# A change to a kernel

A Trainium2 kernel in raw Bass. Each change is traced through the code before it is run; then its result is given, and at the end why.

## The inputs

From the reference program:

~~~python
D_MODEL = 1024
BATCH = 1
SEQ = 256
DEPTH = 2
MIX_WIDTH = D_MODEL
GDN_HEADS = 4
GDN_HEAD_DIM = 128
GDN_WIDTH = GDN_HEADS * GDN_HEAD_DIM
GDN_CONV = 4
GDN_CHUNK = 64
NSA_HEADS = 8
NSA_KV_HEADS = 2
NSA_HEAD_DIM = 64
NSA_WIDTH = NSA_HEADS * NSA_HEAD_DIM
NSA_KV_WIDTH = NSA_KV_HEADS * NSA_HEAD_DIM
CMP_LEN = 32
CMP_STRIDE = 16
CMP_HIDDEN = 2 * NSA_HEAD_DIM
SEL_BLOCK = 64
N_SELECT = 16
WINDOW = 512
Q_BLOCK = 128
ROPE_THETA = 500000.0
ROT_DIM = NSA_HEAD_DIM // 4
D_FF = 2816
N_ADA = 9
NORM_EPS = 1e-6
IN_SIZES = (3 * GDN_WIDTH, GDN_WIDTH, GDN_HEADS, GDN_HEADS,
            NSA_WIDTH, NSA_KV_WIDTH, NSA_KV_WIDTH, NSA_KV_WIDTH,
            NSA_KV_WIDTH, NSA_KV_WIDTH, NSA_KV_WIDTH, 3 * NSA_HEADS)
IN_WIDTH = sum(IN_SIZES)
N_MIXERS = 2
N_META = 16
BLOCK = 128
EPS = 1e-6
NEG_INF = -1e30
FOX_HEADS = 16
FOX_HEAD_DIM = D_MODEL // FOX_HEADS
FOX_IN = 3 * D_MODEL + FOX_HEADS
FOX_FORGET_BIAS = 2.0
HG_HEADS = 8
HG_KEY_DIM = 128
N_GROUPS = 4
TOP_K = 2
def setup_inputs(seed=0):
    out = dict(first_inputs(seed))
    for name, value in second_inputs(seed + 1).items():
        if name != "x":
            out[name + "_2"] = value
    return out
def setup_inputs(seed=0):
    import zlib
    import numpy as np
    out = dict(_drawn_inputs(seed))
    spreads = {}
    factors = {'norm_g': 2.789,
     'gdn_norm_g': 5.031,
     'cmp_pe_k': 4.696,
     'nsa_norm_g': 4.081,
     'fox_norm_2': 3.613,
     'fox_b_f_2': 2.75,
     'fox_q_norm_2': 4.021,
     'fox_k_norm_2': 7.068,
     'hg_norm_2': 3.996,
     'hg_b_f_2': 64.0,
     'hg_lb_logits_2': 2.976,
     'hg_o_norm_2': 14.468,
     'moe_b_grp_2': 23.765,
     'moe_b_rt_2': 16.221,
     'moe_norm_2': 6.003}
    for name, (base, spread) in spreads.items():
        noise = np.random.default_rng([zlib.crc32(name.encode()), seed]).standard_normal(out[name].shape)
        drawn = base * np.exp(spread * noise) if base else spread * noise
        out[name] = jnp.asarray(drawn.astype(out[name].dtype))
    for name, factor in factors.items():
        out[name] = (out[name] * factor).astype(out[name].dtype)
    return out
~~~

## The kernel

This version passes the check below. Parts that the changes do not touch are left out, as marked.

~~~python
from contextlib import ExitStack
import numpy as np
import concourse.bass as bass
from concourse import mybir
P = 128
D = 1024
KC = D // P
T1 = 256
META = 16
T2 = T1 + META
DEPTH = 2
NADA = 9 * D // P
# ... lines 13 to 15 left out
NE = 32
# ... lines 17 to 19 left out
FOXH, FOXD = 16, 64
HGH = 8
NCMP = 15
ROT = 16
LEVELS = 7
RING = 8
COLS = 256
SLAB = KC * COLS
NEG = -1e30
KT2 = ((0, META), (META, P), (META + P, P))
# ... lines 30 to 32 left out
HI_RING = 6
# ... lines 34 to 38 left out
def layout(items):
    at, out = 0, {}
    for name, width in items:
        out[name] = (at, width)
# ... lines 43 to 49 stand in the diff
                    ("kg", 1), ("hg_g", KC), ("hg_bf", KC), ("hg_lb", 2 * KC), ("hg_og", 1),
                    ("moe_g", 2 * KC), ("a_log", DEPTH * GH), ("dt", DEPTH * GH), ("moe_b", DEPTH * 36),
                    ("fox_bf_row", FOXH), ("w2k", DEPTH * 64), ("w2v", DEPTH * 64), ("pek", DEPTH * 16),
                    ("pev", DEPTH * 16), ("wf", KC * FOXH), ("wr", DEPTH * KC * 36)])
# ... lines 54 to 60 left out
    for at, layer, first in (((0, 0), 0, ADA_PART), ((0, 1), 1, 0), ((1, 0), 1, ADA_PART)):
# ... lines 62 to 71 left out
    for st in stages:
# ... lines 73 to 97 left out
                out += [("edown", st[1], e, h, "pe") for h in range(2)]
    return out
def nth_slab(st, slab, n):
# ... lines 101 to 106 stand in the diff
    for s in plan:
        if s[0] == "gate":
            out.append(("up_done", count["up_done"] + 2))
            continue
        if s[0] == "up":
            name, n = "up_done", 2
        elif s[0] == "eup":
            name, n = "xu", s[3]
            if n == 0:
                out.append((name, count[name] + 1))
# ... lines 117 to 122 stand in the diff
            name, n = ("ada_rows" if s[3] == "pe" else "ada_acc"), 1
            count["ada_acc"] += s[3] == "pe"
        else:
            name, n = "proj_done", slab_jobs(s)
        count[name] += n
# ... lines 128 to 132 left out
def stage_jobs(st):
    out = []
    if st[0] == "mix":
        out += [("qkv", c, c // 2, c % 2 * P, "act") for c in range(12)]
        out += [("z", c, 6 + c // 2, c % 2 * P, "act") for c in range(4)]
        out += [("nq", c, 8 + c // 2, c % 2 * P, "act") for c in range(4)]
        out += [("nk", 0, 10, 0, "act"), ("vc", 0, 10, P, "act")]
        for i, slab in ((1, 11), (2, 12)):
            out += [("nk", i, slab, 0, "act")] + [("vtok", (i - 1, t), slab, P, "dve") for t in range(2)]
        out += [("gba", t, 13, 0, "dve") for t in range(2)]
        out += [("cmp", c, 14 + c, 0, "act") for c in range(2)]
        out += [("out", c, 16 + c // 2, c % 2 * P, "dve") for c in range(KC)]
    elif st[0] == "fox":
        out += [("fq", c, c // 2, c % 2 * P, "dve") for c in range(2 * KC)]
        out += [("fv", (i, t), 8 + i, 0, "act") for i in range(4) for t in range(3)]
# ... lines 148 to 155 stand in the diff
    jobs, read, n = [], [], {"act": 0, "dve": 0}
    for st in stages:
        for j in stage_jobs(st):
            n[j[4]] += 1
            jobs.append(j)
# ... lines 161 to 166 left out
    for st in stages:
# ... lines 168 to 173 left out
        elif st[0] in ("mix", "fox", "hg"):
# ... lines 175 to 185 left out
def slab_array(s, a):
    k = s[0]
    part = lambda w, i, at=0: rows(w[:, at + i * COLS:at + (i + 1) * COLS], KC)
# ... lines 189 to 211 left out
    if k == "eup":
        w = a["moe_w_up_2"][s[1], s[2]][s[4] * 512:(s[4] + 1) * 512]
        return rows(np.concatenate([w[:, s[3] * STEP:(s[3] + 1) * STEP], w[:, 512 + s[3] * STEP:512 + (s[3] + 1) * STEP]],
                                   axis=1), 4)
# ... lines 216 to 239 left out
    return np.ascontiguousarray(np.concatenate([parts[n] for n in VEC], axis=1))
def const_pack():
# ... lines 242 to 245 left out
    rope = np.zeros((P, P))
    for p in range(P):
        if p % 64 < 8:
            rope[p + 8, p] = -1.0
        elif p % 64 < 16:
            rope[p - 8, p] = 1.0
    out["rope"] = rope
# ... lines 253 to 259 stand in the diff
    out["invf"] = np.where(d < ROT, inv, 0.0)[:, None]
    out["eps"] = np.full((P, 1), 1e-6)
    out["rev"] = np.broadcast_to(PER_GROUP - np.arange(PER_GROUP)[None], (P, PER_GROUP))
    out["sel"] = (r % 32 == 0)[:, None]
    out["iota"] = np.broadcast_to(np.arange(SLOTS)[None], (P, SLOTS))
    out["slot_id"] = r[:, None] % W + W * np.arange(NE)[None]
    return np.ascontiguousarray(np.concatenate([np.asarray(out[n], np.float32) for n in CONST], axis=1))
# ... lines 267 to 278 left out
class Marks:
# ... lines 280 to 286 left out
    def value(self, engine, key):
        return self.noted[engine][key] if self.noted else 1
def build(nc, ap, stages, marks):
    plan = slab_plan(stages)
    free = releases(plan)
    with ExitStack() as ctx:
        sb = lambda name, shape, dt=F32: ctx.enter_context(nc.sbuf_tensor(name, shape, dt))
# ... lines 294 to 303 left out
        sil = sb("sil", [P, 2, T2])
# ... lines 305 to 313 left out
        ps = ctx.enter_context(nc.psum_tensor("ps", [P, 8, 512], F32))
        col = lambda name, i=0, n=1: vec[:, VEC[name][0] + i:VEC[name][0] + i + n]
        cst = lambda name, i=0, n=P: const[:, CONST[name][0] + i:CONST[name][0] + i + n]
        ident, ones, upper = cst("ident"), cst("ones"), cst("upper")
        eps = cst("eps", 0, 1)
        def view(at, *shape, whole=arena):
            n = int(np.prod(shape))
            v = whole[:, at:at + n]
            if len(shape) == 1:
                return v
            names = "abcd"[:len(shape)]
            return v.rearrange(f"p ({' '.join(names)}) -> p {' '.join(names)}", **dict(zip(names, shape)))
# ... lines 326 to 346 left out
        def _(sp):
# ... lines 348 to 352 left out
            def load(i):
                if i >= RING:
                    name, value = free[i - RING]
                    sp.wait_ge(s[name], value)
# ... lines 357 to 360 left out
            name, value = x_written(stages)[-1]
            sp.wait_ge(s[name], value)
            sp.dma_start(ap["outT"].rearrange("p (k n) -> p k n", k=KC), x[:, :, META:T2]).then_inc(s["out_done"], 16)
            sp.wait_ge(s["out_done"], 16)
        def stepper(engine, l=None, path="sparse"):
            eng = {"pe": nc.tensor, "act": nc.scalar, "dve": nc.vector}[engine]
            name = (lambda e: e + "_step") if l is None else (lambda e: f"{path}_{e}{l}")
            def mark(ins, *key):
                marks.put(name(engine), key)
                ins.then_inc(s[name(engine)], 1)
            def await_(other, *key):
                eng.wait_ge(s[name(other)], marks.value(name(other), key))
            return mark, await_
        jobs, job_read = job_table(stages)
        written = x_written(stages)
        bank = lambda i, n=512: ps[:, i, 0:n]
# ... lines 377 to 380 left out
        VB, KBE, KD, DECT, LL, QE, TT, OT, NW, STATE, VN = (11300, 12324, 13348, 14372, 15396, 16420, 17444, 18468,
                                                           19492, 20004, 20516)
        ATT = DECT
        FQ, FK, FV, LF, CQ, NCUM = 0, 2176, 4352, 7424, 7568, 7616
        PB, PT, RTMP, STAT = (11300, 12388, 13924, 14500)
        OACC = 14600
# ... lines 387 to 397 left out
        before = lambda q, e: sum(j[4] == e for j in jobs[:job_at[q]])
        act_before = lambda q: before(q, "act")
# ... lines 400 to 405 left out
        def attn_operands(st, br, i, j):
# ... lines 407 to 412 left out
            if br == 0:
                vv = [[(0, NCMP, view(VCMP, 2, 64)[0:NCMP, e])] for e in range(2)]
                return nqk[:, j], view(KCMP, NCMP), vv, KT1, NCMP
            vals = view(VT, 2, 2, P)
            vv = [[(k0, kn, vals[0:kn, br - 1, t, 64 * e:64 * e + 64]) for t, (k0, kn) in enumerate(KT1[:i + 1])]
                  for e in range(2)]
            return nqk[:, j], nqk[:, 4 + br], vv, KT1, sum(KT1[i])
# ... lines 420 to 425 stand in the diff
                                                                        15520, 16032, 17056, 17600)
        HTLO = 18144
        LG, SEL, GOH, GCAND, GEXP, EL, ECAND, EL2, TOP1, TOP2 = (RT, RT + 108, RT + 236, RT + 248, RT + 260, RT + 272,
                                                                RT + 296, RT + 368, RT + 320, RT + 344)
        GMAX, GIDX, EMAX1, EIDX1, EMAX2, EIDX2, GSUM, PAIR, GDEN = (RT + 204 + 3 * i for i in range(9))
        POSQ, SLOT, SLQ, GATE = GBC, RT + 392, RT + 398, RT + 404
# ... lines 432 to 441 left out
        part = lambda at, *shape: view(at, *shape, whole=arena_parts)
# ... lines 443 to 477 left out
        def _(pe):
            trip = [None]
            def w(name, value, per_trip):
                pe.wait_ge(s[name], value if trip[0] is None else trip[0] * per_trip + value)
# ... lines 482 to 484 left out
            mark, await_ = stepper("pe")
            def run_jobs(q, st, lo, hi, slab, job, rhs=h, h_at=None, behind=False):
                n = T1 if st[0] == "mix" else T2
# ... lines 488 to 494 stand in the diff
                                pe.wait_ge(s["ada_col"], shares_before(q))
# ... lines 496 to 503 stand in the diff
                        pe_col = "pev" if idx else "pek"
                        for i2 in range(16):
                            nc.tensor.matmul(ps[:, b, 0:2 * NCMP], wt[:, i2, :], kc2[:, idx, :, 2 * i2:2 * i2 + 225:16],
                                             start=(i2 == 0), stop=(i2 == 15))
                        for i2 in range(16):
                            mm = nc.tensor.matmul(ps[:, b, 64:65], wt[:, i2, :], col(pe_col, st[1] * 16 + i2),
                                                  start=(i2 == 0), stop=(i2 == 15))
                    elif kind in ("vtok", "gba", "fv", "hv"):
                        t = idx if kind == "gba" else idx[1]
                        at, size = (KT1 if st[0] == "mix" else KT2)[t]
                        width = {"vtok": P, "gba": 32}.get(kind, COLS)
                        if kind == "gba":
                            wt = ring[:, nth_slab(st, slab, sl) % RING, 0:KC * 32].rearrange("p (k n) -> p k n", k=KC)
                        for k in range(KC):
                            mm = nc.tensor.matmul(ps[0:size, b, 0:width], rhs[:, k, at:at + size],
                                                  wt[:, k, c0:c0 + width], start=(k == 0), stop=(k == KC - 1))
                    else:
                        for k in range(KC):
                            if h_at and i == 0:
                                pe.wait_ge(s[h_at[0]], h_at[1] + k + 1)
                            mm = nc.tensor.matmul(bank(b, n), wt[:, k, c0:c0 + P], rhs[:, k, 0:n],
                                                  start=(k == 0), stop=(k == KC - 1))
                    mm.then_inc(s["proj_done"], 1)
                    if behind:
                        ss_behind(q + 1, idx)
            def gdn(q, l):
# ... lines 530 to 538 left out
                name, value = job_read[proj_end(q) - 1]
# ... lines 540 to 599 left out
                kbe, vb, kd = view(KBE, 8, P), view(VB, 8, P), view(KD, 8, P)
                nw, vn, st1, att, qe = view(NW, 4, P), hid_v, view(STATE, 4, P), view(ATT, 8, P), view(QE, 8, P)
                for t in range(2):
                    await_("dve", q, "u", LEVELS - 1, t)
# ... lines 604 to 638 left out
                    mm = nc.tensor.matmul(ps[:, 4 + j // 2, j % 2 * T1:j % 2 * T1 + T1], cst("rope"), nqk[:, j],
                                          start=True, stop=True)
                    if j % 2 or j == 6:
                        mark(mm, q, "rot", j // 2)
            def nsa_compressed(q, l):
                hc = view(HC, 2, 2 * NCMP)
                pe.wait_ge(s["proj_act"], act_before(q) + 26)
# ... lines 646 to 704 left out
            def turn_outputs(q, st):
# ... lines 706 to 708 left out
                for i, (at, qn) in enumerate(tiles):
                    for j in range(0, chunks, 4):
# ... lines 711 to 713 left out
                        for c in range(4):
                            src = view(OACC, len(tiles), chunks * P)[0:qn, i, (j + c) * P:(j + c + 1) * P]
# ... lines 716 to 727 left out
            def fox_forget(q):
# ... lines 729 to 735 left out
                lf = view(LF, 3, FOXH)
                await_("dve", q, "lf", 2)
                for t, (at, size) in enumerate(KT2):
                    for u in range(t + 1):
                        un = KT2[u][1]
                        m = (upper if u == t else ones)[0:un, 0:size]
                        mm = nc.tensor.matmul(ps[0:size, 4 + t, 0:FOXH], m, lf[0:un, u], start=(u == 0), stop=(u == t))
                    mark(mm, q, "cq", t)
                for t, (at, size) in enumerate(KT2):
                    for u in range(t + 1):
                        un = KT2[u][1]
# ... lines 747 to 776 stand in the diff
                            await_("dve", q, "hst", t - 1)
# ... lines 778 to 784 stand in the diff
                        await_("dve", q, "hst", t - 1)
                        await_("act", q, "ho", t - 1)
                    for i in range(HGH):
                        o = ps[:, 6 + i // 4, i % 4 * P:i % 4 * P + n]
                        mm = nc.tensor.matmul(o, hv[0:n, t, i * P:(i + 1) * P], sc[0:n, i, 0:n], start=True,
# ... lines 790 to 793 left out
                    if t < 2:
                        await_("act", q, "hkdt", t)
# ... lines 796 to 841 left out
            def slot_rows(q):
                await_("dve", q, "gates")
                for t, (at, size) in enumerate(KT2):
                    for v, c in enumerate((SLQ, SLQ + 1, GATE, GATE + 1)):
                        value = view(c + 2 * t, 1)[0:size].to_broadcast([size, P])
# ... lines 847 to 918 left out
            def route(q, l, h_at):
                wr = col("wr", l * KC * 36, KC * 36).rearrange("p (k n) -> p k n", k=KC)
                for k in range(KC):
                    pe.wait_ge(s["h_mul"], h_at + k + 1)
# ... lines 923 to 1049 left out
            def up_split(t, i, n, first=False, h_at=None):
                for f in range(2):
# ... lines 1052 to 1054 left out
                    for j in range(2):
# ... lines 1056 to 1059 left out
                        for k in range(KC):
                            if h_at is not None and f == 0 and j == 0:
                                pe.wait_ge(s["h_lo"], h_at + k + 1)
# ... lines 1063 to 1080 left out
            for q, st in enumerate(stages):
# ... lines 1082 to 1116 left out
                elif st[0] == "mix":
                    job = job_at[q]
                    run_jobs(q, st, 0, 30, slab, job, h_at=("h_ready", n_ready - KC))
                    pe.wait_ge(s["proj_act"], act_before(q) + 24)
# ... lines 1121 to 1138 left out
                elif st[0] == "fox":
# ... lines 1140 to 1143 left out
                    pe.wait_ge(s["proj_act"], act_before(q) + 12)
# ... lines 1145 to 1148 left out
                    turn_outputs(q, st)
                    await_("act", q, "y_att", 5)
                    run_jobs(q, st, 28, 36, slab, job, behind=True)
# ... lines 1152 to 1160 stand in the diff
                elif st[0] == "moe":
                    moe_pe(q, st[1], slab, n_mul - KC)
                    slab += 6 * NE
        @block.scalar
        def _(act):
            chain = [0]
            trip = [None]
            def w(name, value, per_trip):
                act.wait_ge(s[name], value if trip[0] is None else trip[0] * per_trip + value)
# ... lines 1170 to 1173 left out
            def split_hi(i):
                m = split_at[i]
                slab_here(act, i)
                if m >= HI_RING:
                    name, value = free[split_slabs[m - HI_RING]]
                    act.wait_ge(s[name], value)
                nc.scalar.copy(hi_slab(i), slab_view(i)).then_inc(s["w_hi"], 1)
            mark, await_ = stepper("act")
            def take(j):
                act.wait_ge(s["proj_done"], j + 1)
# ... lines 1184 to 1253 left out
            def nsa_blocks(q, l, job):
                kc2, nqk = view(KC2, 2, 2, T1), view(NQK, 7, T1)
                await_("dve", q, "roped", 2)
                act.wait_ge(s["proj_act"], act_before(q) + 22)
# ... lines 1258 to 1262 left out
            def attention(q, st):
# ... lines 1264 to 1266 left out
                scale = 0.125 if st[0] == "mix" else 1.0
# ... lines 1268 to 1277 left out
                def copy(n):
                    br, i, j = units[n]
                    _, _, vv, tiles, keys = attn_operands(st, br, i, j)
                    qn = tiles[i][1]
                    await_("pe", q, "turn", n)
                    if n >= 2:
                        await_("pe", q, "pv", n - 2)
                    for e in range(2):
                        c = 0
                        if vv[e][0][1] < P:
                            kn = vv[e][0][1]
                            ins = nc.scalar.copy(pt[0:kn, n % 2, e, 0:qn], ps[0:kn, 4 + e, 0:qn])
                            c = 1
                        if c < len(vv[e]):
                            m = len(vv[e])
                            ins = nc.scalar.copy(pt[:, n % 2, e, c * P:m * P], ps[:, 4 + e, c * P:m * P])
                    mark(ins, q, "pt", n)
# ... lines 1295 to 1305 left out
            def take_outputs(q, st):
# ... lines 1307 to 1309 left out
                for i, (at, qn) in enumerate(tiles):
                    for j in range(0, chunks, 4):
                        await_("pe", q, "y_att", n)
                        first = (4 if st[0] == "mix" else 0) + j
                        src = ps[:, n % 4, :].rearrange("p (a n) -> p a n", a=4)[:, :, 0:qn]
# ... lines 1315 to 1337 left out
            def value_in(q, job, i):
                idx = stage_jobs(("fox",))[i][1]
                act.wait_ge(s["proj_done"], job + i + 1)
                size = KT2[idx[1]][1]
                nc.scalar.copy(view(FV, 3, D)[0:size, idx[1], idx[0] * COLS:(idx[0] + 1) * COLS],
                               ps[0:size, (job + i) % 4, 0:COLS]).then_inc(s["proj_act"], 1)
            def fox_forget(q):
# ... lines 1345 to 1352 left out
                mark(nc.scalar.activation(view(NCUM, T2)[0:FOXH], ps[0:FOXH, 7, 0:T2], ACT.Copy, scale=-1.0), q, "ncum")
            def hg_act(q, job, st):
                hq, hk, hb, hgt = view(HQ, KC, T2), view(HK, KC, T2), view(HB, KC, T2), view(HG, KC, T2)
# ... lines 1356 to 1371 stand in the diff
                        ins = nc.scalar.activation(hk[:, idx - KC], src, ACT.Sigmoid, bias=col("hg_bf", idx - KC))
# ... lines 1373 to 1399 stand in the diff
                            await_("pe", q, "hst", t - 1)
                        for b in range(2):
# ... lines 1402 to 1412 stand in the diff
                for c in range(KC):
                    await_("pe", q, "hon", c)
                    mark(nc.scalar.activation(sq[:, c], bank(c % 4, T2), ACT.Ln, scale=1.0 / P, bias=eps), q, "hon0", c)
# ... lines 1416 to 1468 left out
            def dense_act(q, l):
                steps = 2 * NE
                mark2, await2 = stepper("act", l, "dense")
                def gates(e):
                    w(f"gb_ps{l}", e + 1, 4)
                    nc.scalar.copy(view(GBC, 2, T2)[:, e % 2], bank(6, T2)).then_inc(s[f"gb_ready{l}"], 1)
                def step(k):
# ... lines 1476 to 1479 left out
                    for f in range(2):
# ... lines 1481 to 1487 left out
                        nc.scalar.activation(sil[:, f, 0:T2], bank(f, T2), ACT.Silu).then_inc(s[f"d_silu{l}"], 1)
# ... lines 1489 to 1508 left out
            def norm_root(q, n_norm, n):
                name, value = written[q]
                nc.scalar.preload_act_table_set("natural_log_exp_and_others")
                for i in range(4):
                    act.wait_ge(s[name], value if name in ("moe_x", "x_in") else value - 6 + 2 * i)
# ... lines 1514 to 1517 left out
                nc.scalar.activation(rstd[:, 0:n], rstd[:, 0:n], ACT.Exp, scale=-0.5).then_inc(s["rstd_ready"], 1)
            def shifted(st, n_h, n, shift):
                for k in range(KC):
                    act.wait_ge(s["h_mul"], n_h + k + 1)
# ... lines 1522 to 1527 left out
            def silu(u, par, n):
                act.wait_ge(s["up_done"], u + 1)
                nc.scalar.activation(sil[:, par, 0:n], ps[:, u % 3, 0:n], ACT.Silu).then_inc(s["silu_done"], 1)
            act.wait_ge(s["consts"], 32)
            nc.scalar.activation(cond[:], col("c", 0, KC), ACT.Silu).then_inc(s["cond_ready"], 1)
# ... lines 1533 to 1536 left out
            for q, st in enumerate(stages):
                slab = slab_at[q]
                if st[0] == "ada":
                    norm_root(q + 1, 0, norm_of(stages[q + 1])[0])
                    for a in range(ADA_PART):
# ... lines 1542 to 1544 left out
                        nc.scalar.copy(acc[:, a % 4, :], ps[:, 4 + a % 2, 0:COLS]).then_inc(s["ada_acc"], 1)
                    continue
                n, scale, shift = norm_of(st)
# ... lines 1548 to 1572 left out
                elif st[0] == "mix":
                    job = job_at[q]
                    qi, zs, nqk = view(QI, 12, T1 + 3), view(ZS, 4, T1), view(NQK, 7, T1)
                    for i, (kind, idx, _, _, eng) in enumerate(stage_jobs(st)[:30]):
                        if eng != "act":
                            continue
                        act.wait_ge(s["proj_done"], job + i + 1)
                        src = bank((job + i) % 4, T1)
# ... lines 1581 to 1586 left out
                        ins.then_inc(s["proj_act"], 1)
# ... lines 1588 to 1590 left out
                    for c in range(2):
                        act.wait_ge(s["proj_done"], job + 31 + c)
# ... lines 1593 to 1595 left out
                        nc.scalar.activation(hc[:, c], ps[:, b, 0:2 * NCMP], ACT.Silu, bias=cb[:, c:c + 1])\
                            .then_inc(s["proj_act"], 1)
# ... lines 1598 to 1617 left out
        def _(dve):
# ... lines 1619 to 1631 left out
            def conv(q, l):
# ... lines 1633 to 1635 left out
                for g in range(3):
                    for tap in range(4):
                        for c in range(4 * g, 4 * g + 4):
                            tapw = col("conv", (4 * l + tap) * 12 + c)
                            src = qi[:, c, tap:tap + T1]
# ... lines 1641 to 1792 left out
            def nsa_rope(q, l):
                nqk, tmp = view(NQK, 7, T1), view(RTMP, 2, T1)
# ... lines 1795 to 1806 left out
            def attention(q, st):
                units = attn_units(st)
                pb, stat = view(PB, 2, 2, T2), view(STAT, 2, 3, 2)
                scale = 0.125 if st[0] == "mix" else 1.0
# ... lines 1811 to 1850 left out
                def output(n):
# ... lines 1852 to 1866 left out
                    for e in range(2):
                        o = oacc[0:qn, i, j * P + 64 * e:j * P + 64 * e + 64]
                        src = ps[0:qn, 6 + n % 2, 64 * e:64 * e + 64]
# ... lines 1870 to 1895 left out
            def fox_qk(q, job):
                for c in range(2 * KC):
                    dve.wait_ge(s["proj_done"], job + c + 1)
                    nc.vector.tensor_copy(fox_chunk(c), bank((job + c) % 4, T2)).then_inc(s["proj_dve"], 1)
# ... lines 1900 to 1906 left out
            def fox_forget(q):
                lf, a, b = view(LF, 3, FOXH), view(LF + 48, 3, FOXH), view(LF + 96, 3, FOXH)
# ... lines 1909 to 1922 left out
            def hg_dve(q, job):
                hq, hk, hb, hgt = view(HQ, KC, T2), view(HK, KC, T2), view(HB, KC, T2), view(HG, KC, T2)
# ... lines 1925 to 1937 left out
                for c in range(KC):
                    dve.wait_ge(s["proj_act"], act_before(q) + KC + c + 1)
                    mark(nc.vector.tensor_scalar(hb[:, c], hk[:, c], lbs[:, 3, c:c + 1], lbs[:, 2, c:c + 1],
                                                 ALU.mult, ALU.add), q, "hf", c)
                for c in range(KC):
                    await_("dve", q, "hf", c)
                    mark(nc.vector.tensor_scalar(hk[:, c], hb[:, c], -1.0, 1.0, ALU.mult, ALU.add), q, "hk", c)
                for t, (at, n) in enumerate(KT2):
                    for c in range(KC):
                        await_("act", q, "lf", c)
# ... lines 1948 to 1989 stand in the diff
                        for half in range(2):
# ... lines 1991 to 2003 stand in the diff
                            src = ps[:, 4 + i // 4, i % 4 * P:(i % 4 + 1) * P]
                            if t == 0:
                                ins = nc.vector.tensor_copy(stt[:, i], src)
# ... lines 2007 to 2012 left out
                ho = view(HO, KC, T2)
# ... lines 2014 to 2035 left out
            def sort_tokens(q, l):
# ... lines 2037 to 2044 left out
                await_("pe", q, "count")
# ... lines 2046 to 2069 left out
                pair, gate = view(PAIR, 3), view(GATE, 3, 2)
# ... lines 2071 to 2082 left out
            def sparse_dve(q, l):
                mark2, await2 = stepper("dve", l)
                sile, hte, hide = view(SILE, 2, 2 * P), view(HTE, 2, 2 * P), view(HIDE, 2, 2 * P)
                ge, tmp, rows4 = view(GE, 2, T2), view(GTMP, 2, T2), view(ROWS, 4, T2)
# ... lines 2087 to 2129 left out
            def first_of(q, name, values, top, cand, index, onehot, n):
                wide = lambda v: v.rearrange("p (t a) -> p t a", a=1).to_broadcast([P, 3, n])
# ... lines 2132 to 2138 left out
                mark(nc.vector.tensor_reduce(index, cand, X_AXIS, ALU.max), q, name + "idx")
                await_("dve", q, name + "idx")
# ... lines 2141 to 2175 left out
            def dense_dve(q, l):
# ... lines 2177 to 2211 left out
                gate, oh = view(GATE, 3, 2), view(OH, 3, 2, NE)
# ... lines 2213 to 2409 left out
~~~

## The check

Each version is built for the chip and then run in the instruction-level simulator with its race detector on. The run must end, and the outputs must be finite and agree with the reference within bounds. A version can fail by a data race, a semaphore race, a deadlock, NaN or inf, wrong values, a read of memory that it has not written, or a refusal by the build. The simulator fills memory that was never written with NaN and refuses most reads of bytes that still belong to an earlier tile.

## Change 1, to the kernel above

~~~diff
--- before.py
+++ after.py
@@ -43,7 +43,7 @@
         at += width
     return out, at
 CONST, NCONST = layout([("ident", P), ("ones", P), ("upper", P), ("negrow", T2), ("strict", P), ("blk64", P),
-                        ("rope", P), ("lev", LEVELS * P), ("levT", LEVELS * P), ("cneg", 2 * NCMP),
+                        ("rope", P), ("lev", LEVELS * P), ("near", 6 * 32), ("cneg", 2 * NCMP),
                         ("invf", 1), ("eps", 1), ("iota", SLOTS), ("slot_id", NE), ("sel", 1), ("rev", PER_GROUP)])
 VEC, NVEC = layout([("c", KC), ("ada_b", DEPTH * NADA), ("norm_g", DEPTH * 3 * KC), ("final_g", KC),
                     ("conv", DEPTH * 4 * 12), ("gdn_g", DEPTH), ("nsa_g", DEPTH), ("fox_g", KC), ("qg", 1),
@@ -101,6 +101,7 @@
     return slab + n + (min(n, ADA_PART) if st[0] == "mix" else 0)
 def slab_width(s):
     return KC * 32 if s[0] == "mixin" and s[2] == 13 else SLAB
+HG_LAST = tuple(range(2, 18, 2)) + (29, 30, 31, 32, 26, 28, 34, 36)
 def releases(plan):
     count = dict(up_done=0, y_done=0, ada_rows=0, ada_acc=0, proj_done=0, xu=0, xd=0)
     out = []
@@ -117,6 +118,10 @@
                 continue
         elif s[0] == "edown":
             name, n = "xd", 1
+        elif s[0] == "hgin":
+            out.append(("proj_done", count["proj_done"] + HG_LAST[s[1]]))
+            count["proj_done"] += HG_LAST[-1] if s[1] == 15 else 0
+            continue
         elif s[0] == "down":
             name, n = "y_done", KC
         elif s[0] == "ada":
@@ -148,8 +153,9 @@
         out += [("out", c, 12 + c // 2, c % 2 * P, "dve") for c in range(KC)]
     elif st[0] == "hg":
         out += [("hq", c, c // 2, c % 2 * P, "act") for c in range(2 * KC)]
-        out += [("hv", (i, t), 8 + i, 0, "act") for i in range(4) for t in range(3)]
-        out += [("hgate", c, 12 + c // 2, c % 2 * P, "act") for c in range(KC)]
+        value = lambda t: [("hv", (i, t), 8 + i, 0, "act") for i in range(4)]
+        gate = lambda c0: [("hgate", c, 12 + c // 2, c % 2 * P, "act") for c in range(c0, c0 + 4)]
+        out += value(0) + value(1) + gate(0) + value(2) + gate(4)
         out += [("out", c, 16 + c // 2, c % 2 * P, "dve") for c in range(KC)]
     return out
 def job_table(stages):
@@ -253,7 +259,8 @@
     lev = [((q // (2 * s) == k // (2 * s)) & (q % (2 * s) >= s) & (k % (2 * s) < s)).astype(float)
            for s in (2 ** i for i in range(LEVELS))]
     out["lev"] = np.concatenate(lev, axis=1)
-    out["levT"] = np.concatenate([m.T for m in lev], axis=1)
+    near = lambda m: m[q, q // 32 * 32 + np.arange(32)[None]]
+    out["near"] = np.concatenate([near(np.eye(P))] + [near(m.T) for m in lev[:5]], axis=1)
     out["cneg"] = np.concatenate([np.where(16 * np.arange(NCMP)[None] + 31 <= t0 + q, 0.0, NEG) for t0, _ in KT1], axis=1)
     d = r % 64
     inv = np.power(np.float32(500000.0), -(d % 8).astype(np.float32) * np.float32(2.0 / ROT))
@@ -420,6 +427,9 @@
         HQ, HB, HK, HG, HV = 0, 2176, 4352, 6528, 8704
         HSC, HE, HTMP, HQE, HKD, HKDT, HST, HO, HLB, HEB = (11776, 12800, 13824, 14848, 15872, 16896, 17920, 18944,
                                                              21120, 21160)
+        HE2, HNEAR = HTMP, 21168
+        hg_jobs = ((16, 20), (20, 28), (28, 36))
+        hg_tmp = sil.rearrange("p a n -> p (a n)")[:, 0:2 * 8 * 32].rearrange("p (b h n) -> p b h n", b=2, h=8)
         RT, GT, GTT, GSEL, GBC = 0, 480, 576, 848, 1392
         MM, OH, POS, PRD, STARTS, CNT, INTS = 1936, 2032, 2224, 2320, 2512, 2544, 2580
         XE, PM, PRQ, ROWS, HTOK, XS, SILE, HTE, HIDE, YSB, GE, GTMP = (2620, 3644, 5276, 5470, 6560, 9632, 14496, 15008,
@@ -488,7 +498,8 @@
                 seen = None
                 for i, (kind, idx, sl, c0, _) in list(enumerate(stage_jobs(st)))[lo:hi]:
                     j = job + i
-                    b = j % 4
+                    turns = 2 if kind in ("hv", "hgate") else 4
+                    b = j % turns
                     if sl != seen:
                         if st[0] == "mix" and 3 <= sl < 14:
                             if sl == 3:
@@ -496,8 +507,8 @@
                             ada_cols(ada_before(q) + sl - 3, sl - 3)
                         slab_here(pe, nth_slab(st, slab, sl))
                         seen = sl
-                    if j >= 4:
-                        pe.wait_ge(s[job_read[j - 4][0]], job_read[j - 4][1])
+                    if j >= turns:
+                        pe.wait_ge(s[job_read[j - turns][0]], job_read[j - turns][1])
                     wt = slab_view(nth_slab(st, slab, sl))
                     if kind == "cmp":
                         wt, kc2 = slab_view(nth_slab(st, slab, sl), 16), view(KC2, 2, 2, T1)
@@ -747,30 +758,45 @@
                         m = (upper if u == t else ones)[0:un, 0:size]
                         mm = nc.tensor.matmul(ps[0:FOXH, 7, at:at + size], lf[0:un, u], m, start=(u == 0), stop=(u == t))
                 mark(mm, q, "ck")
-            def hg_scan(q):
-                e8, sc, kd, kdt, stt = view(HE, 8, P), view(HSC, 8, P), view(HKD, 8, P), view(HKDT, 8, P), view(HST, 8, P)
+            def hg_scan(q, st, slab, job):
+                sc, kd, kdt, stt = view(HSC, 8, P), view(HKD, 8, P), view(HKDT, 8, P), view(HST, 8, P)
                 qeb, hv = view(HQE, 8, P), view(HV, 3, D)
                 hq, hk = view(HQ, KC, T2), view(HK, KC, T2)
                 for t, (at, n) in enumerate(KT2):
                     levels = n.bit_length() - 1
+                    wide = min(n, 32)
+                    todo, end = hg_jobs[t]
                     for lev in range(-1, levels):
-                        b = 2 * (lev % 2)
+                        b = 2 + (lev + 1) % 2
                         if lev >= 0:
                             await_("dve", q, "eq", t, lev)
                         else:
                             await_("dve", q, "hk", KC - 1)
                         if t and lev < 1:
-                            await_("dve", q, "hsum", t - 1)
+                            await_("act", q, "hsum", t - 1)
                         if lev >= 1:
                             await_("dve", q, "hmask", t, lev - 2)
+                        ev = view(HE2 if lev % 2 else HE, 8, P)
                         for i in range(HGH):
                             if lev < 0:
                                 lhs, rhs = hk[:, i, at:at + n], hq[:, i, at:at + n]
                             else:
-                                lhs = rhs = e8[:, i, 0:n]
-                            mm = nc.tensor.matmul(ps[0:n, b + i // 4, i % 4 * P:i % 4 * P + n], lhs, rhs,
-                                                  start=True, stop=True)
+                                lhs = rhs = ev[:, i]
+                            if lev == 6:
+                                mm = nc.tensor.matmul(ps[0:64, b, 64 * i:64 * i + 64], lhs[:, 0:64], rhs[:, 64:128],
+                                                      start=True, stop=True)
+                            elif lev == 5:
+                                for c in (0, 64):
+                                    mm = nc.tensor.matmul(ps[c:c + 32, b, 32 * i:32 * i + 32], lhs[:, c:c + 32],
+                                                          rhs[:, c + 32:c + 64], start=True, stop=True)
+                            else:
+                                for c in range(0, n, wide):
+                                    mm = nc.tensor.matmul(ps[c:c + wide, b, 32 * i:32 * i + wide], lhs[:, c:c + wide],
+                                                          rhs[:, c:c + wide], start=True, stop=True)
                         mark(mm, q, "hs", t, lev)
+                        if todo < end:
+                            run_jobs(q, st, todo, todo + 1, slab, job)
+                            todo += 1
                     if t < 2:
                         await_("dve", q, "hkd", t)
                         if t:
@@ -778,7 +804,8 @@
                         for i in range(HGH):
                             mm = nc.tensor.transpose(ps[0:n, 4 + i // 4, i % 4 * P:(i % 4 + 1) * P], kd[:, i, 0:n], ident)
                         mark(mm, q, "hkdt", t)
-                    await_("dve", q, "hsum", t)
+                    await_("act", q, "hsum", t)
+                    pe.wait_ge(s["proj_act"], act_before(q) + (20, 24, 32)[t])
                     await_("act", q, "hqe", t)
                     await_("dve", q, "hqe", t)
                     if t:
@@ -1152,9 +1179,8 @@
                     slab += 16
                 elif st[0] == "hg":
                     job = job_at[q]
-                    run_jobs(q, st, 0, 36, slab, job, h_at=("h_mul", n_mul - KC))
-                    pe.wait_ge(s["proj_act"], act_before(q) + 36)
-                    hg_scan(q)
+                    run_jobs(q, st, 0, 16, slab, job, h_at=("h_mul", n_mul - KC))
+                    hg_scan(q, st, slab, job)
                     await_("dve", q, "y_hg")
                     run_jobs(q, st, 36, 44, slab, job, behind=True)
                     slab += 20
@@ -1356,16 +1382,10 @@
                 lbs = view(HLB, 4, KC)
                 await_("dve", q, "lb0")
                 mark(nc.scalar.activation(lbs[:, 0:2], lbs[:, 0:2], ACT.Exp), q, "lb")
-                order = [i for i, j in enumerate(stage_jobs(st)) if j[4] == "act"]
-                for i in order:
+                def take(i):
                     kind, idx, _, _, _ = stage_jobs(st)[i]
-                    if kind == "hgate" and idx == 0:
-                        nc.scalar.preload_act_table_set("natural_log_exp_and_others")
-                        for c in range(KC):
-                            await_("dve", q, "hk", c)
-                            mark(nc.scalar.activation(hb[:, c], hb[:, c], ACT.Ln), q, "lf", c)
                     act.wait_ge(s["proj_done"], job + i + 1)
-                    src = bank((job + i) % 4, T2)
+                    src = bank((job + i) % (4 if kind == "hq" else 2), T2)
                     if kind == "hq" and idx < KC:
                         ins = nc.scalar.activation(hq[:, idx], src, ACT.Silu)
                     elif kind == "hq":
@@ -1373,27 +1393,52 @@
                     elif kind == "hv":
                         size = KT2[idx[1]][1]
                         ins = nc.scalar.copy(view(HV, 3, D)[0:size, idx[1], idx[0] * COLS:(idx[0] + 1) * COLS],
-                                             ps[0:size, (job + i) % 4, 0:COLS])
+                                             ps[0:size, (job + i) % 2, 0:COLS])
                     else:
-                        ins = nc.scalar.activation(hgt[:, idx], src, ACT.Silu)
+                        ins = nc.scalar.copy(hgt[:, idx], src)
                     ins.then_inc(s["proj_act"], 1)
+                for i in range(16):
+                    take(i)
                 nc.scalar.preload_act_table_set("natural_log_exp_and_others")
-                e8, kd, qeb, kdt, ho = view(HE, 8, P), view(HKD, 8, P), view(HQE, 8, P), view(HKDT, 8, P), view(HO, KC, T2)
+                for c in range(KC):
+                    await_("dve", q, "hk", c)
+                    mark(nc.scalar.activation(hb[:, c], hb[:, c], ACT.Ln), q, "lf", c)
+                kd, qeb, kdt, ho = view(HKD, 8, P), view(HQE, 8, P), view(HKDT, 8, P), view(HO, KC, T2)
+                sc, near = view(HSC, 8, P), view(HNEAR, 8, 32)
                 for t, (at, n) in enumerate(KT2):
+                    levels = n.bit_length() - 1
+                    def decay(lev):
+                        await_("dve", q, "dif", t, lev)
+                        sz = 1 << lev
+                        v = view(HE2 if lev % 2 else HE, 8, P)[:, :, 0:n].rearrange("p h (m a b) -> p h m a b", a=2, b=sz)
+                        nc.scalar.activation(v[:, :, :, 0], v[:, :, :, 0], ACT.Exp, scale=-1.0)
+                        mark(nc.scalar.activation(v[:, :, :, 1], v[:, :, :, 1], ACT.Exp), q, "ee", t, lev)
                     await_("dve", q, "cum", t)
                     if t:
                         await_("pe", q, "ho", t - 1)
+                    decay(0)
+                    decay(1)
                     mark(nc.scalar.activation(qeb[:, :, 0:n], hb[:, :, at:at + n], ACT.Exp), q, "hqe", t)
                     await_("dve", q, "kdd", t)
                     mark(nc.scalar.activation(kd[:, :, 0:n], kd[:, :, 0:n], ACT.Exp), q, "kdd", t)
                     if t == 1:
                         mark(nc.scalar.activation(view(HEB, 8), hb[:, :, at + n - 1], ACT.Exp), q, "heb")
-                    for lev in range(n.bit_length() - 1):
-                        await_("dve", q, "dif", t, lev)
-                        sz = 1 << lev
-                        v = e8[:, :, 0:n].rearrange("p h (m a b) -> p h m a b", a=2, b=sz)
-                        nc.scalar.activation(v[:, :, :, 0], v[:, :, :, 0], ACT.Exp, scale=-1.0)
-                        mark(nc.scalar.activation(v[:, :, :, 1], v[:, :, :, 1], ACT.Exp), q, "ee", t, lev)
+                    for k, i in enumerate(range(*hg_jobs[t])):
+                        take(i)
+                        if k + 2 < levels:
+                            decay(k + 2)
+                    if t:
+                        await_("pe", q, "hs", t, 5)
+                        for c in (0, 64):
+                            nc.scalar.copy(sc[c:c + 32, :, c + 32:c + 64],
+                                           ps[c:c + 32, 2, 0:256].rearrange("p (h n) -> p h n", h=8))
+                        await_("pe", q, "hs", t, 6)
+                        nc.scalar.copy(sc[0:64, :, 64:128], ps[0:64, 3, :].rearrange("p (h n) -> p h n", h=8))
+                    wide = min(n, 32)
+                    await_("dve", q, "hacc", t, min(levels, 5) - 1)
+                    for c in range(0, n, wide):
+                        ins = nc.scalar.copy(sc[c:c + wide, :, c:c + wide], near[c:c + wide, :, 0:wide])
+                    mark(ins, q, "hsum", t)
                     if t < 2:
                         await_("pe", q, "hkdt", t)
                         if t:
@@ -1402,11 +1447,15 @@
                             ins = nc.scalar.copy(kdt[0:n, 4 * b:4 * b + 4],
                                                  ps[0:n, 4 + b, :].rearrange("p (a n) -> p a n", a=4))
                         mark(ins, q, "hkdt", t)
+                    else:
+                        act.wait_ge(s["proj_act"], act_before(q) + 36)
+                        mark(nc.scalar.activation(hgt, hgt, ACT.Silu), q, "hgate")
                     await_("pe", q, "ho", t)
                     for b in range(2):
                         ins = nc.scalar.copy(ho[:, 4 * b:4 * b + 4, at:at + n],
                                              ps[:, 6 + b, :].rearrange("p (a n) -> p a n", a=4)[:, :, 0:n])
                     mark(ins, q, "ho", t)
+                nc.scalar.preload_act_table_set("natural_log_exp_and_others")
                 await_("act", q, "ho", 2)
                 for b in range(2):
                     mark(nc.scalar.activation(sq[:, 4 * b:4 * b + 4], ho[:, 4 * b:4 * b + 4], ACT.Square), q, "hosq", b)
@@ -1948,42 +1997,38 @@
                         ins = nc.vector.tensor_tensor_scan(hb[:, c, at:at + n], ones[:, 0:n], hb[:, c, at:at + n], 0.0,
                                                            ALU.mult, ALU.add)
                     mark(ins, q, "cum", t)
-                e8, sc, kd, tmp = view(HE, 8, P), view(HSC, 8, P), view(HKD, 8, P), view(HTMP, 8, P)
+                kd, near = view(HKD, 8, P), view(HNEAR, 8, 32)
+                mark(nc.vector.memset(view(HSC, 8, P), 0.0), q, "hzero")
                 qeb, stt = view(HQE, 8, P), view(HST, 8, P)
                 def masked(t, n, lev):
+                    wide = min(n, 32)
                     await_("pe", q, "hs", t, lev)
-                    m = (ident if lev < 0 else cst("levT", lev * P))[0:n, 0:n]
-                    m = m.rearrange("p (a n) -> p a n", a=1).to_broadcast([n, 8, n])
-                    b = 2 * (lev % 2)
-                    src = ps[0:n, b:b + 2, :].rearrange("p b (a n) -> p (b a) n", a=4)[:, :, 0:n]
+                    m = cst("near", 32 * (lev + 1), wide)[0:n].rearrange("p (a n) -> p a n", a=1).to_broadcast([n, 8, wide])
+                    src = ps[0:n, 2 + (lev + 1) % 2, 0:256].rearrange("p (a n) -> p a n", a=8)[:, :, 0:wide]
                     if lev < 0:
                         if t:
-                            await_("pe", q, "ho", t - 1)
-                        mark(nc.vector.tensor_tensor(sc[0:n, :, 0:n], src, m, ALU.mult), q, "hmask", t, lev)
+                            await_("act", q, "hsum", t - 1)
+                        mark(nc.vector.tensor_tensor(near[0:n, :, 0:wide], src, m, ALU.mult), q, "hmask", t, lev)
                         return
-                    mark(nc.vector.tensor_tensor(tmp[0:n, :, 0:n], src, m, ALU.mult), q, "hmask", t, lev)
+                    part = hg_tmp[0:n, lev % 2, :, 0:wide]
+                    if lev >= 2:
+                        await_("dve", q, "hacc", t, lev - 2)
+                    elif t:
+                        await_("dve", q, "hacc", t - 1, min(KT2[t - 1][1].bit_length() - 1, 5) - 1)
+                    mark(nc.vector.tensor_tensor(part, src, m, ALU.mult), q, "hmask", t, lev)
                     await_("dve", q, "hmask", t, lev)
-                    mark(nc.vector.tensor_tensor(sc[0:n, :, 0:n], sc[0:n, :, 0:n], tmp[0:n, :, 0:n], ALU.add),
-                         q, *(("hsum", t) if lev == n.bit_length() - 2 else ("hacc", t, lev)))
+                    mark(nc.vector.tensor_tensor(near[0:n, :, 0:wide], near[0:n, :, 0:wide], part, ALU.add),
+                         q, "hacc", t, lev)
                 for t, (at, n) in enumerate(KT2):
                     levels = n.bit_length() - 1
                     await_("dve", q, "cum", t)
-                    end = hb[:, :, at + n - 1:at + n].to_broadcast([P, 8, n])
-                    if t:
-                        await_("pe", q, "hkdt", t - 1)
-                    mark(nc.vector.tensor_tensor(kd[:, :, 0:n], end, hb[:, :, at:at + n], ALU.subtract), q, "kdd", t)
-                    await_("act", q, "hqe", t)
-                    mark(nc.vector.tensor_tensor(qeb[:, :, 0:n], qeb[:, :, 0:n], hq[:, :, at:at + n], ALU.mult),
-                         q, "hqe", t)
-                    await_("act", q, "kdd", t)
-                    mark(nc.vector.tensor_tensor(kd[:, :, 0:n], kd[:, :, 0:n], hk[:, :, at:at + n], ALU.mult),
-                         q, "hkd", t)
-                    for lev in range(levels):
+                    split = lambda v, sz: v.rearrange("p h (m a b) -> p h m a b", a=2, b=sz)
+                    every = lambda lev: view(HE2 if lev % 2 else HE, 8, P)[:, :, 0:n]
+                    def differences(lev):
                         sz = 1 << lev
-                        split = lambda v: v.rearrange("p h (m a b) -> p h m a b", a=2, b=sz)
-                        ev, bv = split(e8[:, :, 0:n]), split(hb[:, :, at:at + n])
-                        if lev:
-                            await_("pe", q, "hs", t, lev - 1)
+                        ev, bv = split(every(lev), sz), split(hb[:, :, at:at + n], sz)
+                        if lev >= 2:
+                            await_("pe", q, "hs", t, lev - 2)
                         elif t:
                             await_("pe", q, "hs", t - 1, KT2[t - 1][1].bit_length() - 2)
                         m = n // (2 * sz)
@@ -1991,13 +2036,36 @@
                             ref = bv[:, :, :, 0, sz - 1:sz].to_broadcast([P, 8, m, sz])
                             ins = nc.vector.tensor_tensor(ev[:, :, :, half], bv[:, :, :, half], ref, ALU.subtract)
                         mark(ins, q, "dif", t, lev)
-                        masked(t, n, lev - 1)
+                    def weighted(lev):
+                        ev = split(every(lev), 1 << lev)
+                        qv, kv = split(hq[:, :, at:at + n], 1 << lev), split(hk[:, :, at:at + n], 1 << lev)
                         await_("act", q, "ee", t, lev)
-                        qv, kv = split(hq[:, :, at:at + n]), split(hk[:, :, at:at + n])
                         nc.vector.tensor_tensor(ev[:, :, :, 0], ev[:, :, :, 0], kv[:, :, :, 0], ALU.mult)
                         mark(nc.vector.tensor_tensor(ev[:, :, :, 1], ev[:, :, :, 1], qv[:, :, :, 1], ALU.mult),
                              q, "eq", t, lev)
-                    masked(t, n, levels - 1)
+                    differences(0)
+                    differences(1)
+                    end = hb[:, :, at + n - 1:at + n].to_broadcast([P, 8, n])
+                    if t:
+                        await_("pe", q, "hkdt", t - 1)
+                    mark(nc.vector.tensor_tensor(kd[:, :, 0:n], end, hb[:, :, at:at + n], ALU.subtract), q, "kdd", t)
+                    weighted(0)
+                    weighted(1)
+                    for lev in range(levels):
+                        if lev < 6:
+                            masked(t, n, lev - 1)
+                        if lev + 2 < levels:
+                            differences(lev + 2)
+                            weighted(lev + 2)
+                        if lev == 1:
+                            await_("act", q, "hqe", t)
+                            mark(nc.vector.tensor_tensor(qeb[:, :, 0:n], qeb[:, :, 0:n], hq[:, :, at:at + n], ALU.mult),
+                                 q, "hqe", t)
+                            await_("act", q, "kdd", t)
+                            mark(nc.vector.tensor_tensor(kd[:, :, 0:n], kd[:, :, 0:n], hk[:, :, at:at + n], ALU.mult),
+                                 q, "hkd", t)
+                    if levels < 6:
+                        masked(t, n, levels - 1)
                     if t < 2:
                         await_("pe", q, "hst", t)
                         for i in range(HGH):
~~~

### Trace

Step 1. The hunks.
- Constants: "levT" (896 columns) becomes "near" (192 columns), the identity and levels 0–4 in 32-wide diagonal blocks.
- `HG_LAST` and `releases`: proj_done thresholds for "hgin" slabs.
- `stage_jobs`: value jobs go t-major, gates are interleaved.
- Arena: `HE2` aliases HTMP, HNEAR = 21168, `hg_tmp` lies in `sil`.
- `run_jobs`: hv/hgate jobs take banks 0–1 with two turns.
- PE `hg_scan`: scores in banks 2/3, jobs inside the level loop.
- ACT: `take`, `decay`, the `sc` copies, a late Silu on `hgt`.
- DVE: zeroing of `sc`, `near` accumulation, levels two ahead.

Step 2. Do job counts and releases agree? Jobs 16–19 are hv t=0, 20–23 hv t=1, 24–27 gates 0–3, 28–31 hv t=2, 32–35 gates 4–7. Slab 8+i is last read by job 28+i, so counts are 29..32. Slab 12 (gates 0,1) ends at 26, 13 at 28, 14 at 34, 15 at 36. `HG_LAST` lists exactly `29, 30, 31, 32, 26, 28, 34, 36`. Slabs 8–15 fill eight ring slots; slab 12 waits slab 4 (10), slab 15 waits slab 7 (16), slab 16 waits slab 8 (29). All these counts arrive without the later slab. `hg_jobs` gives 4, 8, 8 jobs against 5, 8, 8 level trips, so all are issued. The PE waits `(20, 24, 32)[t]`, and hv(t) ends at ACT counts 20, 24 and 32.

Step 3. Banks 0/1: is the change from four turns to two safe? If job%4 = 0, job 16 takes bank 0, last used by job 12; it waits for job 14's read, later on the same ACT queue and counter. If job%4 = 2, job 16 takes bank 0, last used by job 14 itself. For odd `job` the same holds with bank 1. Job 17 waits for job 15. ACT reads `% 2` for both kinds, matching PE. Out job 36 returns to four turns, but `await_("dve", q, "y_hg")` precedes it, and the output path follows ACT's `ho` 2, which follows its wait for proj_act +36.

Step 4. Banks 2/3: `b = 2 + (lev + 1) % 2`. Level -1 takes bank 2, 0 bank 3, 5 bank 2, 6 bank 3. At t=0 the first write waits "hk" 7, which follows hf 7 and hence proj_act +16, so every hq bank is read. Level lev waits `hmask` lev-2, the previous reader of its bank: level 5 waits hmask 3, level 6 waits hmask 4. For t≥1 levels -1 and 0 wait ACT's `hsum` t-1, which waits the last hacc and, for t=2, ACT's own reads of levels 5 and 6 come earlier on the queue. Is completion implied there? Those copies precede the marked copy on ACT, whose queue the Trainium skill gives as strict FIFO. ACT's bank 2 copy can overlap PE's bank 3 write; they are different banks.

Step 5. Matmul shapes. Outputs begin at partitions 0, 32, 64, 96, M=32, or at 0 with M=64 or 16: legal column tiles. Level 6 fills 8×64 = 512 columns, one bank. Every matmul has start and stop set and nothing accumulates across them, so clearing the bank's bits harms no group; the skill's PSUM page says only bits, not data, are cleared. Reads match writes: at n=16 `src` takes 16 of each 32 columns, the written ones; at n=128 all four quadrants are written.

Step 6. Arithmetic. Rows are keys and columns queries (lhs half 0 carries k, rhs half 1 q). Level 5 gives rows c..c+32, columns c+32..c+64 for c=0,64; level 6 rows 0..64, columns 64..128. `sc` receives exactly these, the 32-wide diagonal blocks come from `near`, the rest is zero. `q` is a column (cneg uses `t0 + q`), so `m[q, q // 32 * 32 + ...]` is [128,32]. Masks index lev+1 in 0..5, and `masked` stops at level 4 for n=128 and at 3 for n=16.

Step 7. `sc` zeros: no one awaits "hzero" by name. It is the first of these DVE marks; ACT's first write to `sc` awaits the later DVE mark hacc(0,3) on the same counter. Closed. At t≥1 ACT awaits PE's ho t-1 before rewriting `sc`.

Step 8. `near` and `hg_tmp`. `near` is rewritten after `await_("act", q, "hsum", t - 1)`. The add of level lev awaits hmask lev, a DVE mark later than hacc lev-1, so its read of `near` is ordered. `hg_tmp` halves alternate; level 2 awaits hacc 0, and levels 0/1 of the next t await the last hacc of t-1. `sil` has 544 columns, 512 used. HE2 takes the place of the removed `tmp`; `differences(lev)` awaits hs lev-2, its parity's last PE read.

Step 9. Deadlock, t=1. PE: hs -1 (after hsum 0), job 20, hs 0, job 21, hs 1, job 22. DVE: dif 0, 1, kdd (hkdt 0 is marked before PE's wait for hsum 0), weighted 0, 1, masked -1, dif 2 (hs 0), weighted 2 (ee 2). ACT reaches decay 2 after take(20), and job 20 follows hs -1 and job 18's read. Middle: hs 3 needs eq 3 (ee 3 after take(21), job after hs 0) and hmask 1. Last: hs 6 needs eq 6; decay(6) follows take(24), issued after hs 3; hmask 4 follows hs 4. Then takes 25–27, hsum, hkdt, ho. PE's transpose needs hkd, marked at DVE lev 1. No cycle. At t=0 decays 2 and 3 follow takes 16 and 17, after hs -1 and hs 0. At t=2 the pattern is that of t=1.

Step 10. Late gate. `hgt` is copied raw, then Silu'd after proj_act +36. Is its consumer protected? DVE's output lines are partly left out, but the "hgate" mark precedes ho 2, hosq and hon0 on act_step, so any wait on those covers it. The natural-log set is preloaded again before Ln. Gate jobs read `h` later than before; `h` is next replaced by y, downstream of this mark.

Step 11. Left out: the arena's size (HNEAR ends at 21424, the old HEB at 21168), any other use of "levT", and the slab names beyond index 15 of hg. The printed lines show no breach in these.

Step 12. No fault follows from the printed lines. The riskiest new access is ACT's assembly of `sc` beside PE's reuse of banks 2/3, closed by `await_("act", q, "hsum", t - 1)`. The forecast is a pass, with the unseen arena size as the main residue.

Verdict before the run: it passes the check (chance of passing: 77 in 100).

### Result

The version passed the check. It also gave the right result on a Trainium2 chip.

## Why change 1 passed

A near version failed with a data race:

~~~text
RaceCondition: Single-core race (core 0)
WRITE(sil) without proper synchronization with prior op READ(sil) which is DVE instruction #2646, but this WRITE is only synchronized with DVE instructions through #2645.
Prior Instruction I-30861 : DVE TensorTensor wait:S[dve_step]>=900 out=[dt.float32@arena_set+21168:[[21640, 16], [32, 8], [1, 16]]] in=[dt.float32@arena_set+21168:[[21640, 16], [32, 8], [1, 16]], dt.float32@sil_set:[[544, 16], [32, 8], [1, 16]]] op=AluOpType.add  update:S[dve_step]++1
[cut]
~~~

From that version to this one:

~~~diff
--- before.py
+++ after.py
@@ -430,5 +430,5 @@
         HE2, HNEAR = HTMP, 21168
         hg_jobs = ((16, 20), (20, 28), (28, 36))
-        hg_tmp = sil.rearrange("p a n -> p (a n)")[:, 0:8 * 32].rearrange("p (h n) -> p h n", h=8)
+        hg_tmp = sil.rearrange("p a n -> p (a n)")[:, 0:2 * 8 * 32].rearrange("p (b h n) -> p b h n", b=2, h=8)
         RT, GT, GTT, GSEL, GBC = 0, 480, 576, 848, 1392
         MM, OH, POS, PRD, STARTS, CNT, INTS = 1936, 2032, 2224, 2320, 2512, 2544, 2580
@@ -2011,7 +2011,12 @@
                         mark(nc.vector.tensor_tensor(near[0:n, :, 0:wide], src, m, ALU.mult), q, "hmask", t, lev)
                         return
-                    mark(nc.vector.tensor_tensor(hg_tmp[0:n, :, 0:wide], src, m, ALU.mult), q, "hmask", t, lev)
+                    part = hg_tmp[0:n, lev % 2, :, 0:wide]
+                    if lev >= 2:
+                        await_("dve", q, "hacc", t, lev - 2)
+                    elif t:
+                        await_("dve", q, "hacc", t - 1, min(KT2[t - 1][1].bit_length() - 1, 5) - 1)
+                    mark(nc.vector.tensor_tensor(part, src, m, ALU.mult), q, "hmask", t, lev)
                     await_("dve", q, "hmask", t, lev)
-                    mark(nc.vector.tensor_tensor(near[0:n, :, 0:wide], near[0:n, :, 0:wide], hg_tmp[0:n, :, 0:wide], ALU.add),
+                    mark(nc.vector.tensor_tensor(near[0:n, :, 0:wide], near[0:n, :, 0:wide], part, ALU.add),
                          q, "hacc", t, lev)
                 for t, (at, n) in enumerate(KT2):
~~~

The fragile place is the product buffer `hg_tmp` in `sil`. DVE writes it in `masked`, reads it in the add, then writes it for the next level.

The near version had one half. Its message names an add reading `sil` and `near` over 16 partitions and 16 columns, so t = 0, and a later WRITE of `sil` ordered only through #2645, one short of the read #2646. The writer is cut, but it is likely the next level's multiply. Level 1's add followed by level 2's multiply fits: with levels = 4, `if lev + 2 < levels` is false at lev 2, so no `ee` wait intervenes. PE's `await_("dve", q, "eq", t, lev)` does not help, because `eq` 2 is marked two levels ahead, before that add.

In the kernel before the change, `eq` of a level was marked after the previous level's add, so the `hs` wait covered it.

Now `lev % 2` picks a half, and `await_("dve", q, "hacc", t, lev - 2)` waits for the last reader of that half. Levels 0 and 1 of a later t wait for the last `hacc` of t - 1 (level 3 or 4). The rule, that reuse of a buffer on DVE needs synchronization with the earlier read, even on the same engine, comes from the message. The Trainium skill warns of same-engine read-after-write on VectorE.

The trace in hindsight. The forecast was right. Step 8 decided it: halves alternate, "level 2 awaits hacc 0", and the next t waits for the last `hacc`, though it did not trace which adds a single half without that wait would leave exposed (level 1's and level 2's at t = 0). Recounted: 2 × 8 × 32 = 512 of 544 columns in `sil`, and HNEAR ends at 21168 + 256 = 21424. The message shows an arena row of 21640 in the near version, which agrees with the pass and settles step 11's doubt about space. Step 6's reading of `q` as a column was inferred from `cneg`; step 10's gate consumer and step 11's remaining items rested on left-out lines. The pass and the right chip result settle these for the inputs run.

To carry over. When a change computes operands several levels ahead, check whether the marks that used to follow a scratch buffer's last read now precede it, and look for a wait on that read before each rewrite, even on the same engine.
